# A change to a kernel

A Trainium2 kernel in raw Bass. Each change is traced through the code before it is run; then its result is given, and at the end why.

## The inputs

From the reference program:

~~~python
D_MODEL = 1024
BATCH = 1
SEQ = 512
DEPTH = 1
CTX_LEN = 256
GRID_W = 64
D_MIX = D_MODEL
D_CONV = D_MIX // 2
D_RWKV = D_MIX - D_CONV
RWKV_HEAD = 64
RWKV_HEADS = D_RWKV // RWKV_HEAD
W_LORA = 64
A_LORA = 64
G_LORA = 128
N_DIR = 2
D_FF = ((8 * D_MODEL // 3 + 127) // 128) * 128
PROJ = 3 * D_CONV + 3 * D_RWKV + W_LORA + A_LORA + G_LORA
RMS_EPS = 1e-6
GN_EPS = 64e-5
DECAY_SCALE = math.exp(-0.5)
MIX_WIDTH = D_MODEL
HG_HEADS = 4
HG_DK = 128
HG_DV = 128
HG_KEY_WIDTH = HG_HEADS * HG_DK
HG_VAL_WIDTH = HG_HEADS * HG_DV
HG_CHUNK = 64
ATT_HEADS = 8
ATT_KV_HEADS = 2
ATT_GROUP = ATT_HEADS // ATT_KV_HEADS
ATT_HD = 64
ATT_Q_WIDTH = ATT_HEADS * ATT_HD
ATT_KV_WIDTH = ATT_KV_HEADS * ATT_HD
WINDOW = 128
ATT_BLOCK = 128
HG_COLS = 2 * HG_KEY_WIDTH + 2 * HG_VAL_WIDTH
ATT_COLS = ATT_Q_WIDTH + 2 * ATT_KV_WIDTH
IN_COLS = HG_COLS + ATT_COLS
D_FF_2 = 2816
CONV_W = 3
EPS = 1e-6
_drawn_inputs = setup_inputs
def setup_inputs(seed=0):
    out = dict(first_inputs(seed))
    for name, value in second_inputs(seed + 1).items():
        if name != "x":
            out[name + "_2"] = value
    return out
def setup_inputs(seed=0):
    import zlib
    import numpy as np
    out = dict(_drawn_inputs(seed))
    spreads = {}
    factors = {'ctx': 3.706,
     'c_ctx': 8.0,
     'rw_w_up': 3.573,
     'rw_k_k': 8.0,
     'rw_k_a': 5.677,
     'rw_ln_g': 3.886,
     'rw_ln_b': 8.0,
     'ffn_conv_b': 8.0,
     'b_attn_2': 3.978,
     'hg_norm_w_2': 5.973,
     'sinks_2': 8.0,
     'norm_ffn_w_2': 3.902,
     'conv_b_2': 5.795,
     'final_norm_w_2': 2.865}
    for name, (base, spread) in spreads.items():
        noise = np.random.default_rng([zlib.crc32(name.encode()), seed]).standard_normal(out[name].shape)
        drawn = base * np.exp(spread * noise) if base else spread * noise
        out[name] = __import__('jax').numpy.asarray(drawn.astype(out[name].dtype))
    for name, factor in factors.items():
        out[name] = (out[name] * factor).astype(out[name].dtype)
    return out
~~~

## The kernel

This version passes the check below. Parts that the changes do not touch are left out, as marked.

~~~python
from contextlib import ExitStack
import numpy as np
import concourse.bass as bass
from concourse import mybir
F32 = mybir.dt.float32
F32R = mybir.dt.float32r
U32 = mybir.dt.uint32
ALU = mybir.AluOpType
ACT = mybir.ActivationFunctionType
AX = mybir.AxisListType
P = 128
D = 1024
KB = D // P
TX = 512
TC = 256
TT = TC + TX
# ... lines 17 to 19 left out
GRID_W = 64
GRID_H = TX // GRID_W
# ... lines 22 to 24 left out
HD = 64
L = 64
NJ = 4
NCC, NCX = TC // L, TX // L
NC = NCC + NCX
LEVELS = 6
HC = 128
# ... lines 32 to 56 left out
def constants():
# ... lines 58 to 61 left out
    def both(a):
# ... lines 63 to 79 left out
        before, upto = (t < s, t <= s) if d == 0 else (t > s, t >= s)
# ... lines 81 to 102 left out
SLOT, DONE = {}, []
_n = _g = 0
for _name, _slots, _per in STAGES:
    SLOT[_name] = _g
# ... lines 107 to 139 left out
def two_blocks(nc, xT, ctxT, vec, con, band, w8, w11, lora, gup, outT):
    with ExitStack() as ctx:
# ... lines 142 to 144 left out
        def sem(*names):
            for name in names:
                s[name] = ctx.enter_context(nc.semaphore(name))
        banks = [ctx.enter_context(nc.psum_tensor(f"bank{b}", [P, 512], F32)) for b in range(8)]
# ... lines 149 to 199 left out
        arena = sb("arena", [P, NARENA])
        class Area:
            def __init__(self, at=0, of=None):
                self.at, self.of = at, arena if of is None else of
            def take(self, *shape):
                n = int(np.prod(shape))
                a = self.of[:, self.at:self.at + n]
                self.at += n
                assert self.at <= NARENA, self.at
                names = " ".join(f"d{i}" for i in range(len(shape)))
                return a.rearrange(f"p ({names}) -> p {names}",
                                   **{f"d{i}": n for i, n in enumerate(shape)}) if len(shape) > 1 else a
# ... lines 212 to 227 left out
        ident, ones, headones = kcol("ident"), kcol("ones"), kcol("headones")
# ... lines 229 to 241 left out
        kk = A1.take(4, TT)
        y_conv, rT, g_lo = px[:, 0:4], px[:, 12:16], px[:, 16]
        y_sum, bonus = px[:, 4:8], px[:, 8:12]
        kv_row = arena[:, 0:9 * TT]
        kT, vT, lowT = kv[:, 0:4], kv[:, 4:8], kv[:, 8]
# ... lines 247 to 256 left out
        ada_row = Area(2 * KB * P).take(4, 4 * P)
        gates = Area(staged).take(2, 2, NC, NJ, L)
        at_scan = staged + 4 * NC * NJ * L
        kk_sq = Area(9 * TT + 4 * TX).take(NJ, TT)
        at_up = at_scan + 4 * KB * P
        gup_sb = gates[:, 0, 1, 2:4].rearrange("p n j t -> p (n j t)")
        xa = Area(0, x[:, :, :].rearrange("p k t -> p (k t)"))
        stat_wide = Area(0, x[:, :, :].rearrange("p k t -> p (k t)")).take(TT // P, 2 * NJ * HD)
        v_x = xa.take(NCX, 2, NJ, L)
        v_c = px[:, 4:8].rearrange("p c (e j t) -> p c e j t", e=2, j=NJ)
        stat = rstd_c[:, 8:8 + 2 * NJ * (TT // P)].rearrange("p (b h) -> p b h", h=2 * NJ)
        AS, AV = Area(at_scan), Area(4 * TT)
        class Scan:
            def __init__(self):
                self.S = AS.take(2, NJ, HD)
                self.w6 = AS.take(NJ, L)
                self.Y1 = AS.take(NJ, L)
                self.pe = AS.take(NJ, L + 1)
            def rest(self, d):
                A = AS if d else AV
                self.ktrt = A.take(3, NJ, 2 * L)
                self.at_nk = A.at
                self.nk = A.take(2, 2, NJ, 2 * L)
                self.cum = [rstd[:, NJ * L * d:NJ * L * d + NJ * L].rearrange("p (j t) -> p j t", j=NJ), AS.take(NJ, L)]
                self.bk = AS.take(NJ, 2, L)
                self.X, self.Y = (AS.take(NJ, L) for _ in range(2))
                self.gu = A.take(NJ, L)
                self.w = AS.take(NJ, 32)
                self.tok = AS.take(NJ, 2, L)
                self.plast = AS.take(3, NJ)
        scans = [Scan(), Scan()]
        assert AS.at <= at_up
        for d, sc in enumerate(scans):
            sc.rest(d)
        at_up2 = scans[1].at_nk + 2 * NJ * 2 * L
        up = Area(at_up2).take(2, 4, P)
        rkr = Area(at_up2 - 4 * TX).take(4, TX)
        assert at_up2 - 4 * TX >= at_up
        state_pad = [gates[:, d, 1, 0:2] for d in range(2)]
        unka = AS.take(NJ)
        ada_row2 = AS.take(4, P)
        assert AV.at <= 9 * TT
        A3 = Area(staged + 6144)
        yst_wide, yc, ysq, y_free, y_free2, y_free3, y_rwkv = (A3.take(4, TX) for _ in range(7))
# ... lines 301 to 333 left out
        pp = [Area(1024 * u).take(2, 2, 2 * HC) for u in range(4)]
        pT = [Area(at_z + 2 * NHB * HC + 1024 * u).take(2, 2, 2, HC) for u in range(2)]
        MIXED = (4, 5, 0, 1, 2, 3, 6, 7)
        def flat2(a):
            return a.rearrange("p h t -> p (h t)")
        def blocks16(a, t=HC):
# ... lines 340 to 350 stand in the diff
                    "gu_mm", "gu", "ds_mm", "S", "y_mm", "y_out", "nx_mm", "w", "dx_mm", "X", "Y1", "Y")
        for d in range(2):
            sem(*(f"{n}{d}" for n in per_scan))
        sem("pad_S")
        sem("pads_clean", "gate_in", "first_tap", "conv", "silu", "val_free")
        sem("masks_in", "lb", "forget", "cum_f", "cum_scan", "keys_hg", "g_silu", "pads2")
        sem("h_d", "h_e", "h_z", "h_mm", "h_s", "h_t", "h_ec", "h_qe", "h_v_mm", "h_v", "h_k_mm", "h_k", "h_ds", "h_S",
            "h_o_mm", "h_o", "h_r_mm", "h_n")
        sem("a_s_mm", "a_ds", "a_p", "a_es", "a_pn", "a_v_mm", "a_v", "a_t_mm", "a_t", "a_o_mm", "a_o")
        sem("mix2", "out")
        sem("dve_step", "act_step", "pool_step")
        class Steps:
            def __init__(self, eng, name):
                self.eng, self.sem, self.n, self.per, self.i = eng, s[name], 0, 0, 0
            def do(self, ins):
                ins.then_inc(self.sem, 1)
                self.n += 1
            def last(self, but=0):
                self.eng.wait_ge(self.sem, self.n - but + self.per * self.i)
# ... lines 370 to 379 left out
        def place(d, n):
            if n < NCC:
                return n * L if d == 0 else TC - L - n * L
            return TC + (n - NCC) * L if d == 0 else TT - L - (n - NCC) * L
# ... lines 384 to 387 left out
        HALVES = (slice(0, HD), slice(HD, P))
        def head(r):
            return r.start // HD
        def across(r):
            return HALVES[1 - head(r)]
        def values(d, n):
            c = place(d, n) // L
# ... lines 395 to 402 stand in the diff
        def four(b, at, w, of=None):
            return b[:, at:at + NJ * (of or w)].rearrange("p (j t) -> p j t", j=NJ)[:, :, 0:w]
        st, table_at = rstd_c[:, 0:8], rstd_c[:, 8:9]
# ... lines 406 to 413 left out
        def _(sp):
            def load(g, i, src, at, used):
                if used is not None:
                    sp.wait_ge(s[used[0]], used[1])
# ... lines 418 to 423 left out
                sp.dma_start(to, ap).then_inc(s[f"slot_in{g % 2}"], 16)
# ... lines 425 to 437 left out
            def load_paced(g, at, m, u):
                sp.wait_ge(s["product"], DONE[g - 2])
                to = ring[:, g % 2, :].rearrange("p (c n) -> p c n", c=2)
                for e in range(PARTS):
                    l = 3 + 2 * u + e // 2
                    sp.wait_ge(s[("nx_mm0", "dx_mm0")[e % 2]], 5 * m + l - 1)
                    c, half = e // 2, slice(KB * P // 2 * (e % 2), KB * P // 2 * (e % 2 + 1))
                    sp.dma_start(to[:, c, half], w8[2 * at + c][:, half]).then_inc(s[f"slot_in{g % 2}"], 16)
            sp.dma_start(v[:, :], vec).then_inc(s["vec_in"], 16)
            def load_ada(first, last):
                for g in range(first, last):
                    sp.dma_start(ada_w[g].rearrange("p e k m -> p e (k m)"),
                                 w8[0:2 * KB].rearrange("(e k) p n -> p e k n", e=2)[:, :, g]).then_inc(s[f"ada_in{g}"], 16)
            sp.dma_start(k_[:, 0:NFIRST], con[:, 0:NFIRST]).then_inc(s["con_in"], 16)
            sp.dma_start(x[:, :, :], xT).then_inc(s["x_in"], 16)
# ... lines 453 to 455 left out
            sp.dma_start(ctx_sb, ctxT).then_inc(s["ctx_in"], 16)
            load_stage("W_IN", w8, 8, 1)
            sp.dma_start(k_[:, NFIRST:NCON], con[:, NFIRST:NCON]).then_inc(s["con_in2"], 16)
            sp.wait_ge(s["product"], DONE[SLOT["W_IN"] - 1])
            for k, r in enumerate(HALVES):
                sp.dma_start(up[r].rearrange("p d j t -> p d (j t)"),
                             lora[r].rearrange("p (d k n) -> p d k n", d=2, k=2)[:, :, k]).then_inc(s["lora_in"], 16)
            load_stage("W_INB", w8, 16)
            load_stage("W_INC", w8, 17)
            g = SLOT["ADA2"]
            for u in range(2):
                load(g + u, 0, w8, 21 + u, FREED[g + u - 2])
            for m in range(8):
                for u in range(2):
# ... lines 470 to 476 stand in the diff
            for n, slot in enumerate((2, 3, 0, 1, 4, 5, 10, 8, 9, 6, 7)):
                g = SLOT["W_IN2"] + n
                load(g, 0, w8, 63 + slot, FREED[g - 2])
                if n == 3:
                    sp.dma_start(band_sb, band[:, 1, :]).then_inc(s["masks_in"], 16)
                    sp.dma_start(k_[:, AT_LEVEL:AT_LEVEL + NLEVEL], con[:, NCON:]).then_inc(s["masks_in"], 16)
# ... lines 483 to 485 left out
            for k in range(0, KB, 2):
                sp.wait_ge(s["normed"], 8 * KB + k + 2)
                sp.dma_start(outT[:, k:k + 2], x[:, k:k + 2, :]).then_inc(s["out"], 16)
            sp.wait_ge(s["out"], 16 * KB // 2)
        @block.tensor
        def _(pe):
            mm = nc.tensor.matmul
# ... lines 493 to 496 left out
            def ada_rows(w, out):
# ... lines 498 to 501 left out
                last.then_inc(s["product"], 1)
            def ada_sums(g):
                pe.wait_ge(s["ada_row"], g + 1)
# ... lines 505 to 514 left out
            def blocks_summed(sums, src, first, last):
                for b, to in enumerate(sums):
                    ins = narrow(to, src[:, P * b:P * b + P], ones[:, 0:1], start=first, stop=last)
# ... lines 518 to 530 left out
            def split_product(out, w, n, hi, lo, k0, first, last, when=None):
                for k in range(n):
                    if when is not None:
                        pe.wait_ge(s[when[0]], when[1] + k + 1)
                    for m, (a, b) in enumerate(((0, lo), (1, hi), (0, hi))):
                        ins = mm(out, w[:, a, k, :], of_block(b, k0 + k),
                                 start=first and k == 0 and m == 0, stop=last and k == n - 1 and m == 2)
                ins.then_inc(s["product"], 1)
            def paired_block(outs, ws, hi, lo, normed, k):
                pe.wait_ge(s["normed"], normed + k + 1)
                for out, w in zip(outs, ws):
                    for m, (a, b) in enumerate(((0, lo), (1, hi), (0, hi))):
                        ins = mm(out, w[:, a, k, :], of_block(b, k), start=k == 0 and m == 0,
# ... lines 544 to 625 left out
            pe.wait_ge(s["con_in"], 16)
            def modulation(g):
                pe.wait_ge(s[f"ada_in{g}"], 16)
# ... lines 629 to 663 left out
            def done(name, d, count):
                if count > 0:
                    pe.wait_ge(s[f"{name}{d}"], count)
            def tiles(out, lhs, rhs):
                for j in range(NJ):
                    for r in HALVES:
                        last = mm(out(j, r), lhs(j, r), rhs(j, r), start=True, stop=True)
# ... lines 671 to 677 stand in the diff
                    last = nc.tensor.transpose(out, stat_wide[:, b, P * j:P * j + P], ident)
                last.then_inc(s["pre_mm"], 1)
            def context_gates(i):
                d = i // 2
                if i >= 2:
                    pe.wait_ge(s["gate"], i - 1)
                for j in range(2):
                    for k, r in enumerate(HALVES):
                        last = mm(banks[2 * (i % 2) + k][:, TC * j:TC * j + TC], up[r, d, 2 * (i % 2) + j, :],
                                  lowT[r, 0:TC], start=True, stop=True)
# ... lines 688 to 705 stand in the diff
            kk_spread(0)
            kk_spread(1)
            pe.wait_ge(s["lora_in"], 32)
            pe.wait_ge(s["low_tanh"], 1)
            context_gates(0)
            context_gates(1)
            kk_spread(2)
# ... lines 713 to 730 stand in the diff
                done("kt", d, q + 1)
                done("bh", d, 2 * q + 2)
                done("kh", d, 2 * q + 2)
                if isx:
                    done("rt", d, q - NCC + 1)
# ... lines 736 to 738 left out
                if q > 0:
                    pe.wait_ge(s[("ada_row", "mod")[d]], 8 + min(q, 8))
# ... lines 741 to 749 left out
            def turned(m, d):
# ... lines 751 to 784 left out
            def results(n, d):
# ... lines 786 to 788 left out
                pe.wait_ge(s[("ada_row", "mod")[d]], 8 + min(n + 2, 8))
# ... lines 790 to 808 left out
            def dx(m, d, l):
# ... lines 810 to 819 left out
                else:
                    last = tiles(lambda j, r: bank[d][2][r, 128 + 32 * j:160 + 32 * j], lambda j, r: sc.w6[r, j, :],
                                 lambda j, r: side(sc.Y[r, j, :], l, 1 - d))
# ... lines 823 to 829 stand in the diff
            def ada_parts(n):
                done("nk", 0, 2 * n + 4)
                for u in range(2):
                    g = SLOT["ADA2"] + 2 * (n + 1) + u
                    slot_ready(pe, g, 0)
                    ada_rows(slot_view(g).rearrange("p (c k) m -> p c k m", c=2), banks[0][:, 2 * P * u:2 * P * u + 2 * P])
            def ada_select(n):
                pe.wait_ge(s["ada_row"], 8 + n + 2)
                done("nk", 1, 2 * n + 4)
                for m in range(4):
                    last = narrow(banks[4][:, 2 * m:2 * m + 2], ada_row2[:, m, :], quarters, start=True, stop=True)
                last.then_inc(s["ada_turned"], 1)
            both = (0, 1)
            for n in range(-2, NC):
# ... lines 844 to 862 stand in the diff
                if n == NC - 1:
                    for d in both:
                        done("Y", d, 5 * NC)
                    gate_products(2, NJ)
# ... lines 867 to 876 stand in the diff
                if inv:
                    for d in both:
                        nx(m, d, 3)
                if n == NC - 2:
                    gate_products(0, 1)
# ... lines 882 to 887 stand in the diff
                if ada:
                    ada_select(n)
                if n >= NCC:
                    for d in both:
                        results(n, d)
                if n == NC - 2:
                    gate_products(1, 2)
# ... lines 895 to 918 stand in the diff
                pe.wait_ge(s[f"y_out{d}"], NCX)
            for j in range(NJ):
                mm(y_means[j][:, :], headones, y_sum[:, j, :], start=True, stop=True).then_inc(s["y_mean"], 1)
# ... lines 922 to 924 left out
            def root_wide(j):
                pe.wait_ge(s["head_root"], 2 + j)
# ... lines 927 to 933 left out
            for j in range(NJ):
                pe.wait_ge(s["head_sq"], NJ + j + 1)
# ... lines 936 to 938 left out
            last.then_inc(s["head_sum"], 1)
# ... lines 940 to 1122 left out
            def out2_begun(first, last):
                for n in range(first, last):
# ... lines 1125 to 1128 left out
                    for c in range(2):
                        for m, (a, b) in enumerate(((0, mx_lo), (1, mx_hi), (0, mx_hi))):
                            ins = mm(banks[2 + c][:, :], w_out2[c][:, a, k, :], of_block(b, k),
# ... lines 1132 to 1217 left out
        def _(se):
# ... lines 1219 to 1270 left out
            def split_normed(shift, to=hf_hi, src=hf):
                for k in range(KB):
                    se.wait_ge(s["h_f"], split_n[0] + k + 1)
                    bias = 0.0 if shift is None else shift[:, k:k + 1]
                    act_f(to[:, k, :], src[:, k, :], ACT.Copy if shift is None else ACT.Identity,
                          bias=bias).then_inc(s["h_hi"], 1)
# ... lines 1277 to 1301 left out
            def take(to, bank, product, **kw):
                se.wait_ge(s["product"], product)
                act_f(to, bank, ACT.Copy, **kw).then_inc(s["taken"], 1)
# ... lines 1305 to 1337 left out
            def key_squares(j):
                act_f(kk_sq[:, j, :], kT[:, j, :], ACT.Square, scale=vcol("kk")[:, j:j + 1]).then_inc(s["head_sq"], 1)
            take_xc(0, 0)
            se.wait_ge(s["taken"], 23)
            se.wait_ge(s["conv_ready"], 1)
# ... lines 1343 to 1348 left out
            se.wait_ge(s["head_rec"], 1)
            act_f(stat_wide.rearrange("p b (h t) -> p b h t", t=HD), spread(stat, TT // P, 2 * NJ, HD), ACT.Sqrt).then_inc(s["head_root"], 1)
            take_xc(1, 1)
            se.wait_ge(s["taken"], TAKEN_IN)
            act_f(lowT[0:64, :], lowT[0:64, :], ACT.Tanh).then_inc(s["low_tanh"], 1)
            gate_bias = vcol("wa0", 2, 2, NJ)
            for i in range(4):
                d = i // 2
                se.wait_ge(s["z_mm"], i + 1)
                for k in range(2):
                    for j in range(2):
                        at = 2 * (i % 2) + j
                        last = act_f(gates[:, d, k, 0:NCC, at, :],
                                     banks[2 * (i % 2) + k][:, TC * j:TC * j + TC].rearrange("p (n t) -> p n t", t=L),
                                     ACT.Sigmoid, bias=gate_bias[:, d, k, at:at + 1])
# ... lines 1364 to 1375 stand in the diff
            def update_in(n, d):
                done("gu_mm", d, 2 * n + 1)
                act_f(scans[d].gu, four(bank[d][3], 0, L), ACT.Copy, scale=-1.0).then_inc(s[f"gu{d}"], 1)
            def update_out(n, d):
# ... lines 1380 to 1383 left out
                for e, r in enumerate(HALVES):
                    act_f(values(d, n)[r, 1 - e], four(bank[d][3], NJ * L, L)[r], ACT.Copy).then_inc(s[f"gu{d}"], 1)
            def state_padded(n, d):
# ... lines 1387 to 1389 left out
                for e, r in enumerate(HALVES):
                    act_f(state_pad[d][r, e], scans[d].S[r, n % 2], ACT.Copy).then_inc(s[f"Sp{d}"], 1)
            def decay_exps(q):
                for d, sc in enumerate(scans):
                    at, end = (1, L - 1) if d == 0 else (0, 0)
                    done("cum", d, q + 1)
                    done("kt", d, q)
                    done("rt", d, q - NCC)
                    done("S", d, q - 2)
                    act_f(sc.pe[:, :, at:at + L], sc.cum[q % 2], ACT.Exp, scale=-DECAY).then_inc(s[f"pe{d}"], 1)
                    act_f(sc.plast[:, q % 3, :], sc.cum[q % 2][:, :, end], ACT.Exp, scale=-DECAY).then_inc(s[f"pe{d}"], 1)
                for d, sc in enumerate(scans):
                    done("pe", d, 2 * q + 2)
                    act_f(sc.cum[q % 2], sc.cum[q % 2], ACT.Exp, scale=DECAY).then_inc(s[f"einv{d}"], 1)
            def tok_out(m, d):
                done("tok_mm", d, m + 1)
                done("ds_mm", d, m)
                act_f(scans[d].tok.rearrange("p j e t -> p (j e t)"), bank[d][1][:, :], ACT.Copy).then_inc(s[f"tok{d}"], 1)
            def first_result(n, d):
# ... lines 1409 to 1417 stand in the diff
                        ins = act_f(keys_made(d, q)[:, j, :], gates[:, d, 1, place(d, q) // L, j, :], ACT.Identity,
                                    scale=vcol("ka")[:, j:j + 1], bias=unka[:, j:j + 1])
                    ins.then_inc(s[f"kd{d}"], 1)
            se.wait_ge(s["presets"], 8)
            steps.do(act_f(unka, vcol("ka"), ACT.Copy, scale=-1.0, bias=1.0))
            steps.last()
# ... lines 1424 to 1434 stand in the diff
                        update_in(n, d)
                    for d in range(2):
                        update_out(n, d)
                if n >= NCC:
# ... lines 1439 to 1442 left out
                if -1 <= n < 7:
                    se.wait_ge(s["product"], DONE[SLOT["ADA2"] + 2 * (n + 1) + 1])
                    act_f(ada_row2.rearrange("p m t -> p (m t)"), banks[0][:, :], ACT.Copy).then_inc(s["ada_row"], 1)
# ... lines 1446 to 1453 left out
                if n == NC - 2:
# ... lines 1455 to 1457 left out
                    for j in range(4):
                        act_f(ycv[0][:, j, :], y_conv[:, j, :], ACT.Copy).then_inc(s["h_hi"], 1)
# ... lines 1460 to 1468 left out
            se.dma_start(x[:, :, :], xT).then_inc(s["x_in"], 16)
            for j in range(NJ):
                se.wait_ge(s["y_centred"], j + 1)
                act_f(ysq[:, j, :], yc[:, j, :], ACT.Square).then_inc(s["head_sq"], 1)
            se.wait_ge(s["head_rec"], 2)
            for j in range(NJ):
                act_f(yst_wide[:, :, j, :].rearrange("p b (h t) -> p b h t", t=HD), spread(yst[:, :, j, :], 4, 2, HD),
                      ACT.Sqrt).then_inc(s["head_root"], 1)
# ... lines 1477 to 1481 left out
            def ffn(first, up, down, taken, name):
# ... lines 1483 to 1486 left out
                def first_tap(i, u):
# ... lines 1488 to 1491 left out
                    act_f(conv[u].rearrange("p (y x) -> p y x", y=GRID_H), pad[u][:, 0:GRID_H, 0:GRID_W], ACT.Identity,
                          scale=tap_w[u][:, 0:1], bias=tap_w[u][:, 9:10]).then_inc(s["first_tap"], 1)
# ... lines 1494 to 1552 left out
            def taken2(t):
                if t < 20:
                    high(w_in2[t % 2], SLOT["W_IN2"] + t // 2 + 1, KB, t % 2 * KB, p_in2 + t + 1, 0, 0)
                bank, bias = banks[t % 2][:, :], vcol("batt")
                se.wait_ge(s["product"], p_in2 + t + 1)
                if t < 4:
                    ins = act_f(cum[:, t, :], bank, ACT.Sigmoid)
                elif t < 8:
                    ins = act_f(qh[:, t - 4, :], bank, ACT.Copy, scale=HC ** -0.5)
                elif t < 12:
                    ins = act_f(vv[:, t - 8, :], bank, ACT.Copy)
                elif t < 14:
                    ins = act_f((ak, av)[t - 12], bank, ACT.Identity, bias=bias[:, t - 8:t - 7])
                elif t < 18:
                    ins = act_f(aq[:, t - 14, :], bank, ACT.Identity, bias=bias[:, t - 14:t - 13])
                else:
                    ins = act_f(g2[:, t - 18, :], bank, ACT.Copy)
# ... lines 1570 to 1590 left out
            def weights_out(u):
# ... lines 1592 to 1595 left out
                for g in range(2):
                    bank = banks[4 + 2 * (u % 2) + g][:, :]
                    src = bank.rearrange("p (a c t) -> p a c t", a=2, c=2)
                    if first:
                        ins = act_f(pT[u % 2][:, g, :, 1, :], src[:, :, 1, :], ACT.Copy)
                    else:
                        ins = act_f(pT[u % 2][:, g].rearrange("p a c t -> p (a c t)"), bank, ACT.Copy)
# ... lines 1603 to 1689 left out
            se.wait_ge(s["head_rec"], 3)
            act_f(st2, st2, ACT.Sqrt).then_inc(s["head_root"], 1)
# ... lines 1692 to 1712 left out
        def _(pool):
            nc.gpsimd.memset(siluc[:, :, :], 0.0).then_inc(s["silu_pad"], 1)
            pool.wait_ge(s["ctx_in"], 16)
# ... lines 1716 to 1718 left out
            pool.wait_ge(s["con_in"], 16)
            pool.wait_ge(s["con_in2"], 16)
            pool.wait_ge(s["product"], DONE[SLOT["ADA2"] - 1])
            for d, sc in enumerate(scans):
                nc.gpsimd.memset(sc.S, 0.0).then_inc(s["presets"], 1)
                nc.gpsimd.memset(sc.w6, 0.0).then_inc(s["presets"], 1)
                nc.gpsimd.memset(sc.pe[:, :, (L if d else 0):(L if d else 0) + 1], 1.0).then_inc(s["presets"], 1)
                nc.gpsimd.tensor_tensor(sc.Y1, ident[:, 0:L].unsqueeze(1).broadcast_to([P, NJ, L]),
                                        ident[:, L:P].unsqueeze(1).broadcast_to([P, NJ, L]),
                                        ALU.add).then_inc(s["presets"], 1)
            def done(name, d, count):
                if count > 0:
                    pool.wait_ge(s[f"{name}{d}"], count)
# ... lines 1732 to 1745 stand in the diff
                done("gu_mm", d, 2 * (q - 3) + 1)
                times(sc.ktrt[:, q % 3, :, 0:L], kk[:, :, at:at + L], sc.pe[:, :, d:d + L], "kt", d)
            def results_decayed(q, d):
                sc, at = scans[d], place(d, q) - TC
                done("y_mm", d, q - 3 - NCC + 1)
                times(sc.ktrt[:, q % 3, :, L:2 * L], rT[:, :, at:at + L], sc.pe[:, :, 1 - d:1 - d + L], "rt", d)
            def erase_decayed(q, d, e):
                sc, r = scans[d], HALVES[e]
                times(sc.bk[r, :, 1 - e, :], gates[r, d, 1, place(d, q) // L], sc.cum[q % 2][r], "bh", d)
# ... lines 1755 to 1761 stand in the diff
            for d in range(2):
                done("einv", d, 1)
                for e in range(2):
                    erase_decayed(0, d, e)
                    keys_decayed(0, d, e)
# ... lines 1767 to 1773 stand in the diff
            for q in range(1, NC):
                for d in range(2):
                    rows_decayed(q, d)
                if q >= NCC:
# ... lines 1778 to 1802 left out
            def accumulate(pairs, base):
                n = len(pairs)
                for k in range(1, KB - 1):
                    pool.wait_ge(s["squares"], base + n * (k + 1))
                    for e, (acc, sq) in enumerate(pairs):
                        if k > 1:
                            steps.last(n - 1 if k < KB - 2 else n - 1 - e)
                        ins = nc.gpsimd.tensor_tensor(acc, sq[:, 0, :] if k == 1 else acc, sq[:, k, :], ALU.add)
                        if k < KB - 2:
                            steps.do(ins)
                        else:
                            ins.then_inc(s["sq_acc"], 1)
# ... lines 1815 to 1836 left out
        def _(dve):
# ... lines 1838 to 1900 left out
            for k in range(1, NSUM):
# ... lines 1902 to 1904 left out
                ins = V.tensor_tensor(acc_x, h[:, 0, :] if k == 1 else acc_x, h[:, k, :], ALU.add)
# ... lines 1906 to 1976 left out
            for j in range(4):
                steps.do(V.scalar_tensor_tensor(t_[:, j, 0:TX - 1], u_[:, j, 1:TX], cw[:, 2, j:j + 1],
                                                t_[:, j, 0:TX - 1], ALU.mult, ALU.add))
            steps.last()
            V.tensor_tensor(cb, cb, t_, ALU.mult).then_inc(s["conv_ready"], 1)
            low_slot(5, 0)
            low_slot(5, 1)
# ... lines 1984 to 1990 stand in the diff
            steps.do(V.tensor_scalar(stat.rearrange("p b h -> p (b h)"), banks[7][:, 0:8 * (TT // P)], 1e-24, None,
                                     ALU.max))
            steps.last()
            V.reciprocal(stat.rearrange("p b h -> p (b h)"),
                         stat.rearrange("p b h -> p (b h)")).then_inc(s["head_rec"], 1)
            for j in range(NJ):
                dve.wait_ge(s["pre_mm"], j + 1)
                V.scalar_tensor_tensor(kk[:, j, TC:TT], kT[:, j, TC:TT], vcol("kk")[:, j:j + 1], banks[6 - 2 * (j % 2)][:, :],
                                       ALU.mult, ALU.mult)
                V.scalar_tensor_tensor(kk[:, j, 0:TC], kT[:, j, 0:TC], vcol("kk")[:, j:j + 1], banks[7 - 2 * (j % 2)][:, 0:TC],
# ... lines 2001 to 2011 stand in the diff
                                ALU.mult).then_inc(s["pre_out"], 1)
            def done(name, d, count):
                if count > 0:
                    dve.wait_ge(s[f"{name}{d}"], count)
# ... lines 2016 to 2018 left out
                return mask.unsqueeze(1).broadcast_to([P, NJ, mask.shape[-1]])
            def running_sums(q, d):
# ... lines 2021 to 2027 stand in the diff
                V.tensor_tensor_scan(to, reset, gate, 0.0, ALU.mult, ALU.add).then_inc(s[f"cum{d}"], 1)
            def w_out(m, d, l):
                sc = scans[d]
# ... lines 2031 to 2051 left out
            def first_level(q, d):
# ... lines 2053 to 2056 left out
                for e, r in enumerate(HALVES):
                    data = sc.nk[:, q % 2, 1 - e, :, 0:L].rearrange("p j (b e) -> p j b e", e=2)[:, :, :, 1 - d]
                    ins = V.copy_predicated(late[r], over(masky1[:, d]).bitcast(U32)[r], data[r])
                ins.then_inc(s[f"Y1{d}"], 1)
# ... lines 2061 to 2079 left out
            def second_result(n, d):
                done("y_mm", d, n - NCC + 1)
                done("y_out", 1 - d, NC - n)
                at = place(d, n) - TC
# ... lines 2084 to 2098 stand in the diff
                if inv:
                    for d in both:
                        w_out(m, d, 2)
                if 1 < q < NC:
                    for d in both:
                        running_sums(q, d)
# ... lines 2105 to 2274 left out
            def taps_grid(i, u):
                to = conv[u].rearrange("p (y x) -> p y x", y=GRID_H)
                for n in range(1, 9):
                    if n > 1:
                        steps.last()
                    ins = V.scalar_tensor_tensor(to, pad[u][:, n // 3:n // 3 + GRID_H, n % 3:n % 3 + GRID_W],
# ... lines 2281 to 2284 left out
            def taps_causal(i, u):
# ... lines 2286 to 2288 left out
                for n in range(1, 3):
                    steps.last()
                    ins = V.scalar_tensor_tensor(conv[u], pad1[u][:, n:n + TX], v[:, bass.ds(f0 + n, 1)], conv[u],
# ... lines 2292 to 2351 left out
            def states(first, last):
                for n in range(first, last):
# ... lines 2354 to 2357 left out
                    else:
                        dve.wait_ge(s["h_S"], n)
                        for hd in range(NH):
                            ins = V.scalar_tensor_tensor(S_in[n + 1][:, hd, :], S_in[n][:, hd, :],
# ... lines 2362 to 2512 left out
def _arrange(a):
# ... lines 2514 to 2530 left out
    lora = np.zeros((P, 2, 2, 4, P), np.float32)
# ... lines 2532 to 2581 left out
~~~

## The check

Each version is built for the chip and then run in the instruction-level simulator with its race detector on. The run must end, and the outputs must be finite and agree with the reference within bounds. A version can fail by a data race, a semaphore race, a deadlock, NaN or inf, wrong values, a read of memory that it has not written, or a refusal by the build. The simulator fills memory that was never written with NaN and refuses most reads of bytes that still belong to an earlier tile. The race detector takes semaphore waits and drains, with what follows from them, as order. Queue order serves between TensorE's matmuls and transposes, except in the row-tile case below; on another engine it does not order a compute instruction's write after an earlier compute instruction's read, whatever the distance. It also counts as data races, when nothing orders them, two engines on one PSUM bank and 32-partition quadrant, reads included; two matmuls from different row tiles of one tiling mode into one bank and quadrant; and two Pool instructions in which different Q7 cores both read or both write the same 16 partitions, the cores being counted from each operand's start partition. A wait on an engine's compute instruction covers its earlier compute instructions. Most reads of SBUF or PSUM bytes last written under another tensor's name are refused, padding included.

## Change 1, to the kernel above

~~~diff
--- before.py
+++ after.py
@@ -340,11 +340,11 @@
             return a.rearrange("p (b t) -> p b t", t=t)
         def keys_of(i):
             return slice(0 if i else HC, 2 * HC)
-        sem("x_in", "ctx_in", "vec_in", "con_in", "con_in2", "lora_in", "gup_in", *(f"ada_in{g}" for g in range(KB)), "slot_in0", "slot_in1")
+        sem("x_in", "ctx_in", "vec_in", "con_in", "con_in2", "lora_in", *(f"ada_in{g}" for g in range(KB)), "slot_in0", "slot_in1")
         sem("product", "taken")
         sem("silu_c", "ada_row", "ada_turned", "mod", "squares", "square_sum", "mean_sq", "root", "root_mm", "sq_acc", "normed")
         sem("w_hi", "w_lo", "h_f", "h_hi", "act_hi", "act_lo")
-        sem("silu_pad", "head_sq", "head_sum", "head_rec", "head_root", "low_tanh", "conv_ready", "presets", "rkr",
+        sem("silu_pad", "head_sq", "head_sum", "head_rec", "head_root", "low_tanh", "conv_ready", "presets", "val_out",
             "z_mm", "gate", "pre_mm", "pre_out")
         sem("y_mean", "y_centred", "y_root_mm", "g_sig", "gate_mm", "gate_gain", "gate_bonus", "mixed")
         per_scan = ("cum", "pe", "einv", "kt", "rt", "bh", "kd", "kh", "nk_mm", "nk", "tok_mm", "tok", "Sp",
@@ -395,8 +395,8 @@
             return v_c[:, c] if c < NCC else v_x[:, c - NCC]
         def keys_made(d, q):
             return gates[:, d, 0, place(d, q - 1) // L] if q else scans[d].tok[:, 0:2].rearrange("p j e t -> p (j e) t")
-        TOKEN_GATE_BANKS = ((0, 1), (2, 3), (6, 7), (2, 3), (6, 7), (3, 7), (3, 7), (3, 7))
-        TOKEN_GATES_AFTER = (3, 4, 4, 4 + 2, 4 + 3, 4 + 5, 4 + 6, 4 + 7)
+        def value_bank(c):
+            return banks[(6, 7, 2, 3)[(c + 1) % 4]]
         def met(n):
             return NCC - 1 - n if n < NCC else 2 * NCC + NCX - 1 - n
         bank = [banks[0:4], banks[4:8]]
@@ -470,7 +470,7 @@
                     g = PACED[2 * m + u]
                     load_paced(g, 21 + g - SLOT["ADA2"], m, u)
             sp.wait_ge(s["bh0"], 2 * NCC)
-            sp.dma_start(gup_sb, gup).then_inc(s["gup_in"], 16)
+            sp.dma_start(gup_sb, gup).then_inc(s["lora_in"], 16)
             load_stage("W_OUT", w8, 37, 2)
             load_stage("UP1", w8, 41)
             load_stage("DOWN1", w11, 0)
@@ -671,7 +671,7 @@
                 return last
             def kk_spread(j):
                 if j > 1:
-                    pe.wait_ge(s["pre_out"], j - 1)
+                    pe.wait_ge(s["pre_out"], NJ + j - 1)
                 early, late = banks[7 - 2 * (j % 2)], banks[6 - 2 * (j % 2)]
                 for b in range(TT // P):
                     out = early[:, P * b:P * b + P] if b < 2 else late[:, P * (b - 2):P * (b - 2) + P]
@@ -688,18 +688,24 @@
                 last.then_inc(s["z_mm"], 1)
             def token_gates(i):
                 d, j = i // NJ, i % NJ
-                pe.wait_ge(s["gate"], TOKEN_GATES_AFTER[i])
                 for k, r in enumerate(HALVES):
-                    last = mm(banks[TOKEN_GATE_BANKS[i][k]][:, :], up[r, d, j, :], lowT[r, TC:TT], start=True, stop=True)
-                last.then_inc(s["z_mm"], 1)
+                    if i:
+                        pe.wait_ge(s["gate"], 4 + 2 * i - 1 + k)
+                    mm(banks[3 + 4 * k][:, :], up[r, d, j, :], lowT[r, TC:TT], start=True,
+                       stop=True).then_inc(s["z_mm"], 1)
             def values_turned(c):
-                pe.wait_ge(s["pre_out"], 2 * NJ + max(c, 0))
+                if c < 3:
+                    pe.wait_ge(s["pre_out"], 2 * NJ)
+                    pe.wait_ge(s["gate"], 4)
+                else:
+                    pe.wait_ge(s["pre_out"], 3 * NJ + c - 3)
+                    pe.wait_ge(s["val_out"], c - 3 + 1)
                 for j in range(NJ):
                     at = (4 + j) * TT + L * c
-                    last = nc.tensor.transpose(banks[6 + c % 2][:, P * j:P * j + P], kv_row[:, at:at + 2 * L], ident)
+                    last = nc.tensor.transpose(value_bank(c)[:, P * j:P * j + P], kv_row[:, at:at + 2 * L], ident)
                 last.then_inc(s["pre_mm"], 1)
             def bonus_sum(j):
-                pe.wait_ge(s["pre_out"], NJ + max(j - 1, 0))
+                pe.wait_ge(s["pre_out"], 2 * NJ + max(j - 1, 0))
                 mm(banks[4 + j % 2][:, :], headones, rkr[:, j, :], start=True, stop=True).then_inc(s["pre_mm"], 1)
             pe.wait_ge(s["taken"], TAKEN_IN)
             pe.wait_ge(s["head_root"], 1)
@@ -713,18 +719,12 @@
             context_gates(2)
             kk_spread(3)
             context_gates(3)
-            pe.wait_ge(s["rkr"], NJ)
+            pe.wait_ge(s["pre_out"], NJ)
             for j in range(NJ):
                 bonus_sum(j)
             for c in range(-1, NC):
                 values_turned(c)
-                if c == 3:
-                    token_gates(0)
-                if c == 7:
-                    token_gates(1)
-            pe.wait_ge(s["pre_out"], 2 * NJ + NC + 1)
-            token_gates(2)
-            pe.wait_ge(s["gate"], 4 + 1)
+            pe.wait_ge(s["pre_out"], 3 * NJ)
             pe.wait_ge(s["presets"], 8)
             def scores(q, d):
                 sc, isx = scans[d], q >= NCC
@@ -823,7 +823,7 @@
                 last.then_inc(s[f"dx_mm{d}"], 1)
             def gate_products(first, last):
                 pe.wait_ge(s["g_sig"], 1)
-                pe.wait_ge(s["gup_in"], 16)
+                pe.wait_ge(s["lora_in"], 48)
                 for j in range(first, last):
                     mm(gate_banks[j][:, :], gup_sb[:, j * P:(j + 1) * P], g_lo, start=True,
                        stop=True).then_inc(s["gate_mm"], 1)
@@ -844,19 +844,20 @@
                 m, q = n + 1, n + 2
                 inv, prep, ada = 0 <= m < NC, q < NC, -1 <= n < 7
                 if n == 0:
-                    pe.wait_ge(s["gate"], 4 + 2 * NJ)
+                    pe.wait_ge(s["gate"], 4 + 4 * NJ)
                 if n >= 0:
                     for d in both:
                         state_in(n, d)
                 if m == 0:
-                    token_gates(5)
                     for d in both:
                         turned(m, d)
+                    pe.wait_ge(s["pre_out"], 3 * NJ + NC)
+                    pe.wait_ge(s["val_out"], NC)
                 if inv:
                     for d in both:
                         nx(m, d, 2)
                 if m == 0:
-                    token_gates(6)
+                    token_gates(0)
                 if n >= 0:
                     for d in both:
                         updates(n, d)
@@ -867,10 +868,10 @@
                 if inv:
                     for d in both:
                         dx(m, d, 2)
-                if m == 0:
-                    token_gates(7)
                 if ada:
                     ada_parts(n)
+                if m == 0:
+                    token_gates(1)
                 if 0 <= n < NC - 1:
                     for d in both:
                         state_terms(n, d)
@@ -882,6 +883,8 @@
                 if 0 < m < NC - 1:
                     for d in both:
                         turned(m, d)
+                if m == 0:
+                    token_gates(2)
                 if inv:
                     for d in both:
                         dx(m, d, 3)
@@ -895,24 +898,33 @@
                 if inv:
                     for d in both:
                         nx(m, d, 4)
+                if m == 0:
+                    token_gates(3)
+                if inv:
                     for d in both:
                         dx(m, d, 4)
+                if m == 0:
+                    token_gates(4)
+                if inv:
                     for d in both:
                         nx(m, d, 5)
                 if prep:
                     scores(q, 0)
-                if q == 0:
-                    token_gates(3)
+                if m == 0:
+                    token_gates(5)
                 if inv:
                     for d in both:
                         dx(m, d, 5)
                 if prep:
                     scores(q, 1)
-                if q == 0:
-                    token_gates(4)
+                if m == 0:
+                    token_gates(6)
                 if inv:
                     for d in both:
                         nx(m, d, 6)
+                if m == 0:
+                    token_gates(7)
+                if inv:
                     for d in both:
                         dx(m, d, 6)
             for d in both:
@@ -1364,12 +1376,11 @@
                 last.then_inc(s["gate"], 1)
             def token_gates(i):
                 d, j = i // NJ, i % NJ
-                se.wait_ge(s["z_mm"], 4 + i + 1)
                 for k in range(2):
-                    last = act_f(gates[:, d, k, NCC:NC, j, :],
-                                 banks[TOKEN_GATE_BANKS[i][k]][:, :].rearrange("p (n t) -> p n t", t=L), ACT.Sigmoid,
-                                 bias=gate_bias[:, d, k, j:j + 1])
-                last.then_inc(s["gate"], 1)
+                    se.wait_ge(s["z_mm"], 4 + 2 * i + k + 1)
+                    act_f(gates[:, d, k, NCC:NC, j, :], banks[3 + 4 * k][:, :].rearrange("p (n t) -> p n t", t=L),
+                          ACT.Sigmoid, bias=gate_bias[:, d, k, j:j + 1]).then_inc(s["gate"], 1)
+            act_f(table_at, ones[:, 0:1], ACT.Exp)
             def done(name, d, count):
                 if count > 0:
                     se.wait_ge(s[f"{name}{d}"], count)
@@ -1409,9 +1420,15 @@
                 done("y_mm", d, n - NCC + 1)
                 at = place(d, n) - TC
                 act_f(y_sum[:, :, at:at + L], four(bank[d][0], 0, L), ACT.Copy).then_inc(s[f"y_out{d}"], 1)
+            def late_values(c):
+                se.wait_ge(s["pre_mm"], 2 * NJ + c + 2)
+                turned = value_bank(c)[:, :].rearrange("p (j e t) -> p e j t", j=NJ, e=2)
+                r = HALVES[1]
+                act_f((v_c[:, c + 1] if c + 1 < NCC else v_x[:, c + 1 - NCC])[r, 1], turned[r, 1],
+                      ACT.Copy).then_inc(s["val_out"], 1)
             def keys_in(q):
                 if q == NCC:
-                    se.wait_ge(s["gate"], 4 + 2 * NJ)
+                    se.wait_ge(s["gate"], 4 + 4 * NJ)
                 for d in range(2):
                     done("cum", d, q)
                     for j in range(NJ):
@@ -1424,11 +1441,21 @@
             se.wait_ge(s["gate"], 4)
             decay_exps(0)
             keys_in(0)
+            for c in range(-1, NC - 1):
+                late_values(c)
             keys_in(1)
-            for i in range(2 * NJ):
+            decay_exps(1)
+            for d in range(2):
+                tok_out(0, d)
+            for i in range(3):
+                token_gates(i)
+            se.wait_ge(s["product"], DONE[SLOT["ADA2"] + 1])
+            act_f(ada_row2.rearrange("p m t -> p (m t)"), banks[0][:, :], ACT.Copy).then_inc(s["ada_row"], 1)
+            for i in range(3, 2 * NJ):
                 token_gates(i)
             act_f(g_lo, g_lo, ACT.Sigmoid).then_inc(s["g_sig"], 1)
-            for n in range(-1, NC):
+            keys_in(2)
+            for n in range(NC):
                 m, q = n + 1, n + 2
                 if n >= 0:
                     for d in range(2):
@@ -1732,14 +1759,20 @@
             steps = Steps(pool, "pool_step")
             def times(to, a, b, name, d):
                 nc.gpsimd.tensor_tensor(to, a, b, ALU.mult).then_inc(s[f"{name}{d}"], 1)
+            def erase_keys(q, d):
+                at, a = place(d, q), gates[:, d, 1, place(d, q) // L]
+                done("kd", d, q + 1)
+                steps.do(nc.gpsimd.tensor_tensor(a, a, kk[:, :, at:at + L], ALU.mult))
+            def write_keys(q, d):
+                at = place(d, q)
+                done("kd", d, q + 1)
+                steps.do(nc.gpsimd.tensor_tensor(keys_made(d, q), keys_made(d, q), kT[:, :, at:at + L], ALU.mult))
             def undecayed(q):
                 if q == NCC:
-                    pool.wait_ge(s["gate"], 4 + 2 * NJ)
+                    pool.wait_ge(s["gate"], 4 + 4 * NJ)
                 for d in range(2):
-                    at, a = place(d, q), gates[:, d, 1, place(d, q) // L]
-                    done("kd", d, q + 1)
-                    steps.do(nc.gpsimd.tensor_tensor(a, a, kk[:, :, at:at + L], ALU.mult))
-                    steps.do(nc.gpsimd.tensor_tensor(keys_made(d, q), keys_made(d, q), kT[:, :, at:at + L], ALU.mult))
+                    erase_keys(q, d)
+                    write_keys(q, d)
             def rows_decayed(q, d):
                 sc, at = scans[d], place(d, q)
                 done("pe", d, 2 * q + 1)
@@ -1755,7 +1788,7 @@
             def keys_decayed(q, d, e):
                 sc, r = scans[d], HALVES[e]
                 times(sc.bk[r, :, e, :], keys_made(d, q)[r], sc.cum[q % 2][r], "kh", d)
-            pool.wait_ge(s["pre_out"], NJ)
+            pool.wait_ge(s["pre_out"], 2 * NJ)
             pool.wait_ge(s["gate"], 4)
             undecayed(0)
             steps.last()
@@ -1767,7 +1800,7 @@
                     done("kh", d, e + 1)
             pool.wait_ge(s["pre_mm"], 2 * NJ)
             rows_decayed(0, 1)
-            pool.wait_ge(s["pre_out"], 2 * NJ)
+            pool.wait_ge(s["pre_out"], 3 * NJ)
             pool.wait_ge(s["pre_mm"], 2 * NJ + NC + 1)
             rows_decayed(0, 0)
             undecayed(1)
@@ -1984,7 +2017,7 @@
             dve.wait_ge(s["taken"], 25)
             for j in range(NJ):
                 V.scalar_tensor_tensor(rkr[:, j, :], rT[:, j, :], vcol("rk")[:, j:j + 1], kT[:, j, TC:TT], ALU.mult,
-                                       ALU.mult).then_inc(s["rkr"], 1)
+                                       ALU.mult).then_inc(s["pre_out"], 1)
             low_up("W_IN", 6, 0, 0)
             low_up("W_IN", 6, 0, 1)
             dve.wait_ge(s["head_sum"], 1)
@@ -2001,11 +2034,9 @@
                                        ALU.mult, ALU.mult).then_inc(s["pre_out"], 1)
             def values_out(c):
                 dve.wait_ge(s["pre_mm"], 2 * NJ + c + 2)
-                turned = banks[6 + c % 2][:, :].rearrange("p (j e t) -> p e j t", j=NJ, e=2)
-                for e, r in enumerate(HALVES):
-                    if 0 <= c + e < NC:
-                        ins = V.tensor_copy((v_c[:, c + e] if c + e < NCC else v_x[:, c + e - NCC])[r, e], turned[r, e])
-                ins.then_inc(s["pre_out"], 1)
+                turned = value_bank(c)[:, :].rearrange("p (j e t) -> p e j t", j=NJ, e=2)
+                r = HALVES[0]
+                V.tensor_copy((v_c[:, c] if c < NCC else v_x[:, c - NCC])[r, 0], turned[r, 0]).then_inc(s["pre_out"], 1)
             def bonus_out(j):
                 dve.wait_ge(s["pre_mm"], NJ + j + 1)
                 V.tensor_tensor(bonus[:, j, :], banks[4 + j % 2][:, :], vT[:, j, TC:TT],
@@ -2021,7 +2052,7 @@
                 done("bh", d, 2 * q - 2)
                 done("kh", d, 2 * q - 2)
                 if q == NCC:
-                    dve.wait_ge(s["gate"], 4 + 2 * NJ)
+                    dve.wait_ge(s["gate"], 4 + 4 * NJ)
                 to, gate = flat(scans[d].cum[q % 2]), flat(gates[:, d, 0, place(d, q) // L])
                 if d == 1:
                     to, gate = to[:, ::-1], gate[:, ::-1]
@@ -2084,15 +2115,16 @@
                 y = y_sum[:, :, at:at + L]
                 V.tensor_tensor(y, four(bank[d][0], 0, L), y, ALU.add).then_inc(s[f"y_out{d}"], 1)
             both = (0, 1)
+            dve.wait_ge(s["gate"], 4)
+            dve.wait_ge(s["presets"], 8)
+            for d in both:
+                running_sums(0, d)
             for j in range(NJ):
                 bonus_out(j)
-            dve.wait_ge(s["gate"], 4)
-            dve.wait_ge(s["presets"], 8)
-            for q in range(2):
-                for d in both:
-                    running_sums(q, d)
-            for c in range(-1, NC):
+            for c in range(NC):
                 values_out(c)
+            for d in both:
+                running_sums(1, d)
             for n in range(-2, NC):
                 m, q = n + 1, n + 2
                 inv, prep, ada = 0 <= m < NC, q < NC, -1 <= n < 7
~~~

### Trace

1. The diff, hunk by hunk.
- Semaphores: `gup_in` and `rkr` go, `val_out` comes.
- `value_bank(c)` gives banks 6, 7, 2, 3 in turn. The token bank tables go.
- The gup load increments `lora_in`.
- `kk_spread` waits on `pre_out` NJ+j-1.
- `token_gates` uses banks 3 and 7, with one increment per half.
- `values_turned` and `bonus_sum` get new waits, and the early token gates go.
- `gate_products` waits `lora_in` 48.
- In the PE loop all eight token gates sit in the trip m == 0. Tokens 5, 6 and 7 come after `scores(1, 0)` or `scores(1, 1)`.
- ACT: split token gates, an Exp into `table_at`, `late_values`, and trip n = -1 written out by hand.
- Pool: `undecayed` is split and its counts move.
- DVE: `rkr` counts in `pre_out`, `values_out` does one half, and the running sums move.

2. The `pre_out` ledger, with NJ=4 and NC=12. DVE gives rkr 1..4, kk 5..8, bonus 9..12, values 13..24. `kk_spread(2)` reuses banks 7 and 6 and waits for 5, which is kk(0). `bonus_sum(0)` waits for 8, and `bonus_sum(2)` waits for 9, which is bonus_out(0), the last reader of bank 4. `bonus_sum(3)` waits for 10. Pool waits for 8 before kk and for 12 before `rows_decayed(0, 0)`. All agree.

3. Value banks. c=-1 goes to bank 6, 0 to 7, 1 to 2, 2 to 3, 3 to 6. For c=3 the waits are `pre_out` 12 and `val_out` 1. DVE never reads c=-1, and `late_values(-1)` is the first `val_out`. For c=7 the waits are 16 and 5, and values_out(3) gives 16 and late_values(3) is the fifth. For c=11 they are 20 and 9, again the readers of c=7. Banks 2 and 3 held context gates, and `pe.wait_ge(s["gate"], 4)` covers those reads.

4. Do DVE and ACT collide in one bank? `values_out` reads `HALVES[0]`, quadrants 0 and 1. `late_values` reads `HALVES[1]`, quadrants 2 and 3. The skill page on PSUM says different quadrants of one bank may be accessed together. Destinations are v[c][0:64, 0] and v[c+1][64:128, 1]. Every piece 0..11 is written in both halves, since late_values runs c=-1..10. The x region also holds `stat_wide`, read by the kk transposes, and the wait on `pre_mm` 9 or more comes after them on PE.

5. The Exp into `table_at` writes rstd_c column 8, which is also `stat`. ACT read it in the Sqrt that gives `head_root`. ACT's later wait on `z_mm` follows PE's `pe.wait_ge(s["head_root"], 1)`, so that read is complete. The input `ones` is a loaded constant.

6. Is there a cycle before the loop? DVE now waits gate 4 and presets 8 before bonus_out. Gate 4 needs context_gates(3), which PE issues before any bonus_sum. Presets need only loads and `product`. ACT's late_values needs decay_exps(0), hence cum 1, which DVE gives before the bonus. PE's values_turned(3) needs val_out 1, and ACT reaches it. decay_exps(1) needs cum 2, after values_out(11). No cycle appears.

7. Token gate counts. For i and k the PE wait is 4+2i-1+k. The previous read of bank 3+4k is gate number 4+2(i-1)+k+1, the same value: i=1, k=0 waits for 5; i=7, k=1 waits for 18. ACT waits z_mm 4+2i+k+1, from 5 to 20. The final gate is 20 = 4+4*NJ in all four waits. The first use of banks 3 and 7 stands behind `pre_out` 24 and `val_out` 12.

8. The ada order in trip n=-1. PE issues ada_parts, tokens 1 and 2, then ada_select, which waits `ada_row` 9. ACT takes tokens 0, 1, 2, then copies banks[0]. That agrees. keys_in(2) comes after token 7. Pool's place for undecayed(2) is in left-out lines, and only if it stood before the q=1 decays would it block scores(1). The lines do not show that.

9. `lora_in` reaches 32 from two lora DMAs, and PE waits for 32 long before. The gup DMA waits bh0 8, and 48 is the total of all three, so no partial fill can meet it.

10. Which memory do the moved token gates read? They read `up[r, d, j, :]` and `lowT[r, TC:TT]`. Offsets: `at_up2 = scans[1].at_nk + 2 * NJ * 2 * L`, that is at_nk+1024, and `up` takes 1024. `nk` is take(2, 2, NJ, 128), so index q%2 = 1 of scan 1 is exactly those 1024 columns. `up` with d=1 is nk[:, 1, 1].

11. `lowT` is kv[:, 8], columns 6144..6912, and TC:TT is 6400..6912. AV starts at 3072: ktrt to 4608, nk to 6656, gu to 6912. nk[:, 1] of scan 0 is 5632..6656, so its second head covers 6400..6656. The first half of lowT[:, TC:TT] is therefore overwritten by the q=1 scores of scan 0.

12. When is nk for q=1 written? It follows `scores(1, d)`, in the PE trip n=-1. Before the change, tokens 5, 6 and 7 were issued ahead of `scores(1, 0)`, so a wait on `nk_mm` covered every read of `up` and `lowT`. After it, the order is scores(1,0), token 5, dx(0,·,5), scores(1,1), token 6, nx(0,·,6), token 7, dx(0,·,6). A writer that waits only on nk_mm0 for q=1 is not ordered with the lowT reads of tokens 5, 6 and 7. One that waits on nk_mm1 is not ordered with the `up` reads of 6 and 7.

13. Could another wait save it? Token 6 itself waits for gate 15, ACT's read of token 5, which holds the token reads back further. A writer placed after dx_mm of level 6 would be covered. The DVE lines that write nk are left out. Scores stand between nx 5 and nx 6, where the natural evacuation falls between levels 5 and 6. No printed line makes the nk writer wait for `z_mm` or `gate`.

14. Weighing. Value banks, counts and start-up order close. The open fault is the reads of `up` and `lowT` by tokens 5 to 7 against the nk writes of q=1. It would be met as a race detector report before any wrong value is compared. The doubt is the unseen place of the nk write. The forecast is a data race.

Verdict before the run: it fails with a data race (chance of passing: 35 in 100).

### Result

The version failed with a data race.

~~~text
RaceCondition: Single-core race (core 0)
WRITE(arena) without proper synchronization with prior op READ(arena) which is PE instruction #1505, but this WRITE is only synchronized with PE instructions through #1504.
Prior Instruction I-1971 :  PE Matmult wait:S[gate]>=13 out=[dt.float32@bank3_set:[[512, 128], [1, 512]]] in=[dt.float32@arena_set+6400:[[41792, 64], [1, 512]], dt.float32@arena_set+38676:[[41792, 64], [1, 128]]] start_tensor_calc=True stop_tensor_calc=True tile_size=(64, 128) tile_position=(0, 0)  update:S[z_mm]++1
Current Instruction I-12361 : DVE TensorTensor out=[dt.float32@arena_set+6144:[[41792, 128], [128, 4], [1, 64]]] in=[dt.float32@bank1_set:[[512, 128], [128, 4], [1, 64]], dt.float32@k__set+898:[[1538, 128], [0, 4], [1, 64]]] op=AluOpType.mult  update:S[nk0]++1
~~~

## Trying a fix

Steps 10 to 12 found this fault. PE #1505 with gate>=13 is token 5, first half, reading `lowT` from column 6400; DVE's write from 6144, counted in `nk0`, is scan 0's nk[:, 1, 1], covered only through #1504, the end of `scores(1, 0)`.

~~~diff
--- before.py
+++ after.py
@@ -905,5 +905,6 @@
                         dx(m, d, 4)
                 if m == 0:
-                    token_gates(4)
+                    for i in range(4, 2 * NJ):
+                        token_gates(i)
                 if inv:
                     for d in both:
@@ -911,6 +912,4 @@
                 if prep:
                     scores(q, 0)
-                if m == 0:
-                    token_gates(5)
                 if inv:
                     for d in both:
@@ -918,11 +917,7 @@
                 if prep:
                     scores(q, 1)
-                if m == 0:
-                    token_gates(6)
                 if inv:
                     for d in both:
                         nx(m, d, 6)
-                if m == 0:
-                    token_gates(7)
                 if inv:
                     for d in both:
~~~

Tokens 5 to 7 now stand before `scores(1, 0)`, so its completion covers their reads of `lowT`, and that of `scores(1, 1)` covers `up`. The counts and banks 3 and 7 stay the same. PE waits longer on `gate`, but ACT needs only `z_mm` and the product of `ada_parts(-1)`, already issued, so no cycle appears. The main doubt is a fault beyond this stop, such as the place of `undecayed(2)` in Pool's left-out lines. Chance of passing: 77 in 100.

The patched version passed the check.

The run confirms that with tokens 5 to 7 ahead of `scores(1, 0)` the check finds no race and no deadlock; the patched version was not run on a chip. The patch cures the fault. It gives up the change's spacing of these tokens among the last scores, `nx` and `dx`; spreading them over earlier levels instead was not run. Step 8's doubt about `undecayed(2)` brought no failure.

## Why change 1 failed

A wait on one PE compute instruction covers the earlier compute ones, by the rule of the check, and no later one. In the kernel before the change, tokens 5 to 7 stood ahead of `scores(1, 0)`, so the wait on the scores protected their operands too. A chip would be exposed as well: the Trainium skill's architecture overview calls unsynchronised concurrent access to the same memory a real hazard.

The trace in hindsight. Steps 11 and 12 decided it: the overlap, and the tokens behind the scores. Step 11 is false in "its second head covers 6400..6656": within `nk[:, 1, 1]`, which starts at 6144, the third and fourth blocks of 128 columns (`j` 2 and 3) cover those columns, and the reported write fills only 64 columns of each. Step 13 left the writer open; the message shows that it has no later PE wait. The `up` overlap of steps 10 and 12, scan 1's `nk[:, 1, 1]` against tokens 6 and 7, is not named by the message; it was likely a second race, and the new order covers it too if its writer waits for `scores(1, 1)`. The lines that write `nk` are left out, and the message shows the wait of scan 0's writer only. Step 8's doubt is settled for the patched version, which ran to the end.

To carry over. When instructions are moved past the one whose semaphore gates another engine's write, compare the bytes of their operands with those of that write: a wait on an earlier instruction of an engine does not by itself cover a later read by that engine.
